# A change to a kernel

A Trainium2 kernel in raw Bass. Each change is traced through the code before it is run; then its result is given, and at the end why.

## The inputs

From the reference program:

~~~python
D_MODEL = 1024
BATCH = 1
SEQ = 256
DEPTH = 2
N_A_LAYERS = max(1, DEPTH // 2)
N_B_LAYERS = DEPTH - N_A_LAYERS
RMS_EPS = 1e-6
NEG_INF = -1e30
MLSTM_HEADS = 4
MLSTM_V_DIM = D_MODEL // MLSTM_HEADS
MLSTM_QK_DIM = MLSTM_V_DIM // 2
MLSTM_CHUNK = 64
GATE_SOFTCAP = 15.0
NSA_HEADS = 16
NSA_HEAD_DIM = D_MODEL // NSA_HEADS
NSA_KV_GROUPS = 4
NSA_GROUP_SIZE = NSA_HEADS // NSA_KV_GROUPS
CMP_BLOCK = 32
CMP_STRIDE = 16
SEL_BLOCK = 64
SEL_TOPK = 16
WINDOW = 512
Q_BLOCK = 128
FORCED_SCORE = 1e6
ROPE_THETA = 500000.0
ROPE_DIM = NSA_HEAD_DIM // 4
MOE_GROUPS = 4
MOE_EXPERTS_PER_GROUP = 8
MOE_EXPERTS = MOE_GROUPS * MOE_EXPERTS_PER_GROUP
MOE_TOPK = 2
MOE_HIDDEN = D_MODEL // 4
kernel_name = 'yoco_mlstm_nsa_hier_moe'
~~~

The reference program's inputs, by name, type and shape:

~~~text
x: float32 [1, 256, 1024]
mlstm_norm: float32 [1, 1024]
mlstm_w_in: float32 [1, 1024, 3080]
mlstm_gate_bias: float32 [1, 8]
mlstm_head_norm: float32 [1, 1024]
mlstm_w_out: float32 [1, 1024, 1024]
kv_norm: float32 [1024]
kv_w: float32 [1024, 1536]
cmp_pe_k: float32 [32, 64]
cmp_w1_k: float32 [2048, 64]
cmp_w2_k: float32 [64, 64]
cmp_pe_v: float32 [32, 64]
cmp_w1_v: float32 [2048, 64]
cmp_w2_v: float32 [64, 64]
nsa_norm: float32 [1, 1024]
nsa_w_q: float32 [1, 1024, 1072]
nsa_w_out: float32 [1, 1024, 1024]
moe_norm: float32 [2, 1024]
moe_w_group: float32 [2, 1024, 4]
moe_b_group: float32 [2, 4]
moe_w_router: float32 [2, 1024, 32]
moe_b_router: float32 [2, 32]
moe_w_gate: float32 [2, 32, 1024, 256]
moe_w_up: float32 [2, 32, 1024, 256]
moe_w_down: float32 [2, 32, 256, 1024]
final_norm: float32 [1024]
~~~

## The kernel

This version passes the check below. Parts that the changes do not touch are left out, as marked.

~~~python
from contextlib import ExitStack
import numpy as np
import concourse.bass as bass
from concourse import mybir
P = 128
D = 1024
S = 256
T = S // P
KT = D // P
EPS = 1e-6
NEG = -1e30
MH, MDK, MDV = 4, 128, 256
SOFTCAP = 15.0
NGATE = 2 * MH
O_GATES = 2 * MH * MDK + 2 * MH * MDV
NH, DH, NG = 16, 64, 4
# ... lines 17 to 25 left out
NE = MG * ME
# ... lines 27 to 29 left out
SLOTS = 2 * S
# ... lines 31 to 34 left out
LC = 512
LOAD = KT * LC
RING = 6
L_A, L_AOUT = 0, 6
L_MOE = (8, 64)
L_KV0, L_CMP, L_KV1, L_Q, L_NOUT = 56, 57, 58, 60, 62
N_LOADS = 112
# ... lines 42 to 48 stand in the diff
    LANDED.append(_count[_n % RING])
def constants():
    f32 = np.float32
# ... lines 52 to 68 left out
        "before": row < col, "ones": np.ones((P, P)), "iota": np.tile(np.arange(SLOTS), (P, 1)),
# ... lines 70 to 75 left out
    at, place = 0, {}
    for name, a in parts.items():
        place[name] = (at, at + a.shape[1])
        at += a.shape[1]
    return np.ascontiguousarray(np.concatenate([np.asarray(a, f32) for a in parts.values()], 1)), place
def build(nc, x, mlstm_norm, mlstm_w_in, mlstm_gate_bias, mlstm_head_norm, mlstm_w_out, kv_norm, kv_w,
# ... lines 82 to 88 stand in the diff
    with ctx:
        def sb(name, shape, dt=fp32):
# ... lines 91 to 103 stand in the diff
            return const[:, place[name][0]:place[name][1]]
# ... lines 105 to 109 left out
        G_A, G_HEAD, G_KV, G_Q, G_MOE = 0, 1, 2, 3, 4
# ... lines 111 to 122 left out
        def cut(a, b, shape=None, parts=P):
            v = area[0:parts, a:b]
            if shape:
                v = v.rearrange(shape[0], **shape[1])
            return v
        qkT = cut(0, 2048, ("p (u t) -> p u t", {"t": S}))
        vA = cut(2048, 4096, ("p (t h v) -> p t h v", {"t": T, "h": MH}))
        og = cut(4096, 6144, ("p (t h v) -> p t h v", {"t": T, "h": MH}))
        EA = cut(6144, 6912, ("p (b n) -> p b n", {"b": 2}))
        PA = cut(6912, 7680, ("p (b n) -> p b n", {"b": 2}))
        gA = [cut(7680 + i * S, 7680 + (i + 1) * S, parts=MH) for i in range(8)]
# ... lines 134 to 141 left out
        KV = cut(0, 3072, ("p (t u n) -> p t u n", {"t": T, "u": 6}))
        QT = cut(3072, 7168, ("p (a r j t) -> p a r j t", {"a": 2, "r": 2, "j": HG}))
        KTn = cut(7168, 8192, ("p (b a t) -> p b a t", {"b": 2, "a": 2}))
        QN = cut(8192, 10240, ("p (t a j r d) -> p t a j r d", {"t": T, "a": 2, "j": HG, "r": 2}))
# ... lines 146 to 161 left out
        nmax = sb("nmax", [P, NBUF, 2])
# ... lines 163 to 169 stand in the diff
        hid = cut(8448, 8704)
        hidT = cut(8704, 8960, ("p (f n) -> p f n", {"f": FT}))
        g1, g2 = cut(8960, 9216), cut(9216, 9472)
        diag = cut(9472, 10496, ("p (t i n) -> p t i n", {"t": T, "i": 4}))
# ... lines 174 to 184 left out
        first = sb("first", [P, NE])
# ... lines 186 to 191 left out
        ex7 = [cut(11520 + 256 * i, 11520 + 256 * i + MAX_EXTRA * NE, ("p (x e) -> p x e", {"e": NE})) for i in range(3)]
        exr = [sb(f"exr{i}", [P, MAX_EXTRA]) for i in range(5)]
        gfin = cut(0, 1024)
# ... lines 195 to 200 stand in the diff
        gfin_in = sem("gfin_in")
        out_done = sem("out_done")
        h_ready = sem("h_ready")
        sq_ready = sem("sq_ready")
        ms_ready = sem("ms_ready")
        rstd_ready = sem("rstd_ready")
        xs_ready = sem("xs_ready")
        xt_done = sem("xt_done")
        xt_ready = sem("xt_ready")
        dve_step = sem("dve_step")
        act_step = sem("act_step")
        const_ready = sem("const_ready")
        dve_final = sem("dve_final")
        terms = sem("terms")
        neghalf_ready = sem("neghalf_ready")
        mgate_done, mgate_ready, mgateT_done, tanh_ready = map(sem, ("mgate_done", "mgate_ready", "mgateT_done", "tanh_ready"))
        logf_ready, am_ready, col_done, col_ready = map(sem, ("logf_ready", "am_ready", "col_done", "col_ready"))
        em_ready = sem("em_ready")
        projA_read = sem("projA_read")
        og_ready = sem("og_ready")
        eA_done, eA_ready, sA_done, pA_ready, numA_done = map(sem, ("eA_done", "eA_ready", "sA_done", "pA_ready", "numA_done"))
        ssA_ready, uA_ready, powA_ready, hsA_ready, hsT_done, hsT_ready = map(sem, (
            "ssA_ready", "uA_ready", "powA_ready", "hsA_ready", "hsT_done", "hsT_ready"))
        projN_read = sem("projN_read")
        ngate_done, ngate_exp, ngate_read = map(sem, ("ngate_done", "ngate_exp", "ngate_read"))
        cT_done, cT_ready, c1_ready, c1_exp, c1s_ready, c2_done, c2_ready, kcT_done, kcT_ready = map(sem, (
# ... lines 227 to 230 left out
        sN_done, mN_ready, eN_ready, pN_ready, ptN_done, ptN_v, ptN_a, oN_done, oN_read = map(sem, (
# ... lines 232 to 234 left out
        sel_ready, diag_ready, bcast_done, bcast_ready, table_ready = map(sem, (
            "sel_ready", "diag_ready", "bcast_done", "bcast_ready", "table_ready"))
        gather_done, gather_v, gather_a, pad_ready = map(sem, ("gather_done", "gather_v", "gather_a", "pad_ready"))
        win_ready, silu_ready, hid_ready, hT_done, hT_ready, y_v, y_a, gt_ready, comb_done = map(sem, (
            "win_ready", "silu_ready", "hid_ready", "hT_done", "hT_ready", "y_v", "y_a", "gt_ready", "comb_done"))
        extra = [{n: sem(f"x_{n}{layer}") for n in ("step", "table", "w", "win", "up", "silu", "hid", "hT_done",
# ... lines 241 to 245 left out
        def columns(n):
            return ring[:, n % RING, :].rearrange("p (k c) -> p k c", k=KT)
        def pair_up(n):
            return ring[:, n % RING, :].rearrange("p (r k f) -> p r k f", r=2, k=KT)
        def pair_down(n):
# ... lines 251 to 256 stand in the diff
            for t in range(T):
# ... lines 258 to 262 left out
            def load(n, src):
                if n >= RING:
                    sp.wait_ge(used, 2 * (n - RING + 1))
                sp.dma_start(columns(n), src).then_inc(load_in[n % RING], 16)
            def load_moe(layer):
                base = L_MOE[layer]
                def turn(i):
                    for j in range(TURN):
                        e = (i * TURN + j) * 2
                        for m, w in enumerate((moe_w_gate, moe_w_up, moe_w_down)):
                            n = base + 3 * j + m
                            sp.wait_ge(used, 2 * (n - RING + 1) + 2 * RING * i)
                            if m == 2:
                                src = w[layer, ds(e, 2)].rearrange("r (f p) d -> p r f d", p=P)
                                sp.dma_start(pair_down(n), src).then_inc(load_in[n % RING], 16)
                            else:
                                src = w[layer, ds(e, 2)].rearrange("r (p k) f -> p r (k f)", k=KT)
# ... lines 280 to 322 left out
        def _(pool):
# ... lines 324 to 333 left out
                               neghalf[:, :], ALU.pow).then_inc(powA_ready, 1)
# ... lines 335 to 345 stand in the diff
            rms(4)
        @block.scalar
        def _(act):
# ... lines 349 to 364 left out
            for dst, src in smalls:
                act.dma_start(dst, src).then_inc(small_in, 16)
            def squares(n):
                for t in range(T):
                    if n == 0:
                        act.wait_ge(x_in[t], 16)
                    else:
# ... lines 372 to 378 stand in the diff
            act.wait_ge(act_step, 2)
# ... lines 380 to 388 stand in the diff
            for hd in range(MH):
# ... lines 390 to 392 left out
                act.activation(EA[:, hd % 2, 0:S], bank[hd % 2][:, 0:S], ACT.Exp, bias=a_col[:, 0, hd:hd + 1]).then_inc(eA_ready, 1)
                act.activation(EA[:, hd % 2, S:S + P], bank[hd % 2][:, S:S + P], ACT.Exp, bias=a_col[:, 1, hd:hd + 1]).then_inc(eA_ready, 1)
            for hd in range(MH):
                for t in range(T):
# ... lines 397 to 404 stand in the diff
                act.activation(one[5][:, :], one[4][:, :], ACT.Exp).then_inc(route_exp2, 1)
                for k in range(1, KT, 2):
                    act.wait_ge(gather_done, KT * layer + k + 1)
                    act.activation(Xs[:, k, 0:SLOTS], bank[k % 4][:, :], ACT.Copy,
                                   scale=gains[:, G_MOE + layer, k:k + 1]).then_inc(gather_a, 1)
# ... lines 410 to 414 left out
                def window(i, j, first):
                    if not first:
                        act.wait_ge(used, base + 6 * (j - 2) + 4 + 6 * TURN * i)
                    for r in range(2):
                        start = act.value_load(table[0:1, ds((i * TURN + j) * 2 + r, 1)], min_val=0, max_val=SLOTS)
                        act.activation(xwin[:, j % 2, r, :, :], Xs[:, :, ds(start, WIN)], ACT.Copy).then_inc(win_ready, 1)
                def turn(i, first=False, last=False):
                    for j in range(TURN):
                        if not (last and j == TURN - 1):
                            window(i, j + 1, first and j + 1 < 2)
                        at = base + 6 * j + 6 * TURN * i
# ... lines 426 to 440 left out
                with act.If(n_top > WIN):
                    act.wait_ge(q["table"], 1)
                    act.wait_ge(comb_done, p0 + PAIRS)
                    def again(j):
                        start = act.value_load(table[0:1, ds(j + T_XFIRST, 1)], min_val=0, max_val=SLOTS)
                        act.activation(xwin[:, 0, 0, :, :], Xs[:, :, ds(start, WIN)], ACT.Copy).then_inc(q["win"], 1)
# ... lines 447 to 449 left out
                        act.activation(hidT[:, :, 0:WIN], bank[7][:, 0:FT * P].rearrange("p (f n) -> p f n", f=FT)[:, :, 0:WIN], ACT.Copy).then_inc(q["hT"], 1)
                    again(0)
                    with act.Fori(1, MAX_EXTRA) as j:
# ... lines 453 to 466 stand in the diff
                    dst, src = KTn[:, 1, :, :], bank[1][:, :]
                else:
                    dst, src = QT[DH:P, (i - 2) // 2, 1, 2 * (i % 2):2 * (i % 2) + 2, :], bank[i % 4][DH:P, :]
                act.activation(dst, src.rearrange("p (a t) -> p a t", a=2), ACT.Copy).then_inc(qkT_a, 1)
# ... lines 471 to 481 left out
            def evac(u):
# ... lines 483 to 486 left out
                act.activation(PTn[:, u % 4, 0:n], bank[2 + u % 2][:, 0:n], ACT.Copy).then_inc(ptN_a, 1)
            exps(0)
            exps(1)
            for u in range(T * NH):
# ... lines 491 to 496 stand in the diff
        def _(dve):
# ... lines 498 to 502 left out
            def scale_rows(n):
                dve.wait_ge(sq_ready, T * (n + 1))
                dve.tensor_scalar(ms[:, :], sq[:, :], 1.0 / D, EPS, ALU.mult, ALU.add).then_inc(ms_ready, 1)
                dve.wait_ge(rstd_ready, n + 1)
                if n < 4:
                    for t in range(T):
                        dve.tensor_scalar(xs[:, t, :, :], h[:, t, :].rearrange("p (q k) -> p k q", k=KT),
                                          rstd[:, t:t + 1], None, ALU.mult).then_inc(xs_ready, 1)
            def evac_xT(done, gain_of):
                for b in range(4):
                    dve.wait_ge(xt_done, done + b + 1)
                    for i, g in enumerate(gain_of):
# ... lines 515 to 539 stand in the diff
            dve.tensor_copy(mask_kb[:, :], c("mask_k")).then_inc(const_ready, 1)
            ones_row = c("ones_s")[0:MH, :]
            dve.wait_ge(logf_ready, 1)
            step(dve.tensor_scalar(gA[3], gA[3], -1.0, None, ALU.mult))
            step(dve.tensor_tensor_scan(gA[4], ones_row, gA[3], 0.0, ALU.mult, ALU.add))
            step(dve.scalar_tensor_tensor(gA[5], gA[0], SOFTCAP, gA[4], ALU.mult, ALU.subtract))
# ... lines 546 to 553 stand in the diff
            for hd in range(MH):
                dve.wait_ge(eA_ready, 2 * hd + 2)
                dve.wait_ge(sA_done, hd + 1)
# ... lines 557 to 562 stand in the diff
            den = bank[3][:, 16:24].rearrange("p (t h) -> p t h", t=T)
# ... lines 564 to 567 left out
            dve.wait_ge(ssA_ready, T * MH)
# ... lines 569 to 575 left out
            for t in range(T):
                for hd in range(MH):
                    step(dve.scalar_tensor_tensor(tmpA[:, t, hd, :], og[:, t, hd, :], 1.0,
                                                  bank[4 + hd][:, t * MDV:(t + 1) * MDV], ALU.add, ALU.mult))
# ... lines 580 to 585 stand in the diff
                                  gains[:, G_HEAD, 2 * b:2 * b + 2].rearrange("p (k o) -> p k o", o=1).to_broadcast([P, 2, S]),
# ... lines 587 to 595 stand in the diff
                step(dve.tensor_tensor(key, vals, top.rearrange("p (t o) -> p t o", o=1).to_broadcast([P, T, n]), ALU.is_ge))
                step(dve.tensor_tensor(key, key, c("desc")[:, 0:n].rearrange("p (o n) -> p o n", o=1).to_broadcast([P, T, n]), ALU.mult))
                step(dve.tensor_reduce(one[9][:, :], key, AX.X, ALU.max))
                step(dve.tensor_tensor(onehot, key, one[9][:, :].rearrange("p (t o) -> p t o", o=1).to_broadcast([P, T, n]), ALU.is_ge))
# ... lines 600 to 605 stand in the diff
                first_max(lg[:, :, 0:MG], one[0][:, :], r4[0][:, :, :], r4[1][:, :, :], MG)
                dve.tensor_tensor(gexp[:, :, :], lg[:, :, 0:MG], one[0][:, :].rearrange("p (t o) -> p t o", o=1).to_broadcast([P, T, MG]),
                                  ALU.subtract).then_inc(route_sub, 1)
# ... lines 609 to 617 left out
                dve.tensor_tensor(one[4][:, :], one[2][:, :], one[1][:, :], ALU.subtract).then_inc(route_sub2, 1)
# ... lines 619 to 697 left out
            def extras(layer, q, weights_of):
# ... lines 699 to 733 left out
                def again(j):
                    at = [0]
# ... lines 736 to 754 left out
            dve.memset(cT[:, :, NG, :], 0.0).then_inc(dve_step, 1)
# ... lines 756 to 762 stand in the diff
                    rotate(KV[:, t, 2 * m, :].rearrange("p (g d) -> p g d", g=NG), t)
                else:
                    ins.then_inc(projN_read, 1)
            def rotate(x4, t):
# ... lines 767 to 772 left out
                dve.tensor_tensor(rb[:, :, HALF:ROPE], x4[:, :, 0:HALF], sin[:, :, HALF:ROPE], ALU.mult).then_inc(dve_step, 1)
# ... lines 774 to 779 stand in the diff
            for b in range(2):
                for half in range(2):
                    dve.wait_ge(cT_done, 2 * b + half + 1)
                    dve.tensor_copy(cT[:, b, 2 * half:2 * half + 2, :],
# ... lines 784 to 789 stand in the diff
# ... lines 790 to 793 left out
# ... lines 794 to 807 stand in the diff
            dve.tensor_tensor(kcn[:, :, 0:ROPE], ra, rb, ALU.add).then_inc(c2_ready, 1)
# ... lines 809 to 820 stand in the diff
                        step(dve.tensor_scalar(x4, src[:, r, :, :], float(DH) ** -0.5, None, ALU.mult))
# ... lines 822 to 827 left out
            for i in (0, 2, 3, 4, 5):
                dve.wait_ge(qkT_done, i + 1)
                if i == 0:
                    dst, src = KTn[:, 0, :, :], bank[0][:, :]
                else:
                    dst, src = QT[0:DH, (i - 2) // 2, 0, 2 * (i % 2):2 * (i % 2) + 2, :], bank[i % 4][0:DH, :]
                dve.tensor_copy(dst, src.rearrange("p (a t) -> p a t", a=2)).then_inc(qkT_v, 1)
# ... lines 835 to 865 left out
            def read_outputs(b):
                dve.wait_ge(oN_done, 4 * (b + 1))
                dve.tensor_copy(xT[0][:, 4 * (b % 2):4 * (b % 2) + 4, b // 2 * P:(b // 2 + 1) * P],
                                bank[4 + b % 2][:, :].rearrange("p (m t) -> p m t", m=4)).then_inc(oN_read, 1)
# ... lines 870 to 876 left out
            for u in range(T * NH):
# ... lines 878 to 880 left out
# ... lines 881 to 886 stand in the diff
# ... lines 887 to 890 left out
        def _(pe):
            mm = nc.tensor.matmul
            def transposes(src, n_ready, ready, done):
                pe.wait_ge(ready, n_ready)
                for b in range(4):
                    for k in (2 * b, 2 * b + 1):
                        for t in range(T):
# ... lines 898 to 912 stand in the diff
            for t in range(T):
                for k in range(KT):
                    ins = mm(bank[0][:, t * NGATE:(t + 1) * NGATE], xT[0][:, k, t * P:(t + 1) * P], w_mgate[:, k, :],
# ... lines 916 to 937 stand in the diff
                    ins = nc.tensor.transpose(bank[3][:, 8 * i + MH * t:8 * i + MH * (t + 1)], g[:, t * P:(t + 1) * P],
                                              ident[0:MH, 0:MH])
            ins.then_inc(col_done, 1)
            pe.wait_ge(const_ready, 3)
            sel = c("sel").rearrange("p (h m) -> p h m", h=MH)
            def exponents(hd):
# ... lines 944 to 946 left out
                mm(b[:, 0:S], sel[0:MH, hd, :], gA[6][:, 0:S], start=True, stop=True)
                mm(b[:, 0:P], ident_b[:, :], mask_kb[:, :], start=False, stop=True, skip_group_check=True)
                mm(b[:, S:S + P], sel[0:MH, hd, :], gA[6][:, P:S], start=True, stop=True)
                mm(b[:, S:S + P], ident_b[:, :], mask_kb[:, :], start=False, stop=True, skip_group_check=True).then_inc(eA_done, 1)
# ... lines 951 to 957 stand in the diff
                if hd:
                    pe.wait_ge(pA_ready, hd)
                mm(bank[2][:, 0:S], qkT[:, MH + hd, 0:P], qkT[:, hd, :], start=True, stop=True)
                mm(bank[2][:, S:S + P], qkT[:, MH + hd, P:S], qkT[:, hd, P:S], start=True, stop=True).then_inc(sA_done, 1)
                pe.wait_ge(pA_ready, hd + 1)
                p = PA[:, hd % 2, :]
                for t, tiles in ((0, [(0, 0)]), (1, [(P, 0), (S, 1)])):
# ... lines 965 to 967 left out
                    for n, (at, s) in enumerate(tiles):
                        ins = mm(bank[3][:, 16 + t * MH + hd:17 + t * MH + hd], p[:, at:at + P], ones[:, 0:1],
# ... lines 970 to 978 stand in the diff
                pe.wait_ge(xt_ready, (8, 20)[layer])
                for t in range(T):
                    for k in range(KT):
# ... lines 982 to 986 left out
                mm(bank[5][:, 0:NE], before, hot[2][:, 0, :], start=True, stop=True)
                mm(bank[5][:, NE:2 * NE], ones, hot[2][:, 0, :], start=True, stop=False)
                mm(bank[5][:, NE:2 * NE], before, hot[2][:, 1, :], start=False, stop=True)
# ... lines 990 to 1000 stand in the diff
                    mm(bank[6 + t][:, :], ones, diag[:, t, :, :].rearrange("p i n -> p (i n)"), start=True, stop=True).then_inc(bcast_done, 1)
# ... lines 1002 to 1082 left out
                        again(j)
# ... lines 1084 to 1090 stand in the diff
                    for g in (2 * half, 2 * half + 1):
                        for t in range(T):
                            ins = nc.tensor.transpose(bank[2 * b + half][0:DH, (g % 2) * S + t * P:(g % 2) * S + (t + 1) * P],
# ... lines 1094 to 1100 left out
            for b in range(2):
                w = ring[0:DH, L_CMP % RING, b * 2048:(b + 1) * 2048].rearrange("d (l f) -> d l f", l=CB)
                for l in range(CB):
# ... lines 1104 to 1117 stand in the diff
                                          kcn[:, 2 * a:2 * a + 2, :].rearrange("p g d -> p (g d)"), ident[0:NCMP, 0:NCMP])
            ins.then_inc(kcT_done, 1)
            for t in range(T):
                for k in range(KT):
                    ins = mm(bank[0][:, t * 64:t * 64 + NBR * NH], xT[1][:, k, t * P:(t + 1) * P], w_ngate[:, k, :],
# ... lines 1123 to 1129 stand in the diff
                if i >= 4:
                    pe.wait_ge((qkT_v, qkT_a)[i - 4], 1)
                if i == 2:
                    pe.wait_ge(projN_read, 14)
                for m in range(2):
                    for t in range(T):
                        if i < 2:
                            src = KV[:, t, 2 + 2 * i, m * P:(m + 1) * P]
                        else:
                            a, j = (i - 2) // 2, 2 * (i % 2) + m
                            src = QN[:, t, a, j, :, :].rearrange("p r d -> p (r d)")
# ... lines 1141 to 1203 left out
                turned(u)
# ... lines 1205 to 1211 stand in the diff
        'cmp_pe_k', 'cmp_w1_k', 'cmp_w2_k', 'cmp_pe_v', 'cmp_w1_v', 'cmp_w2_v', 'nsa_norm', 'nsa_w_q', 'nsa_w_out',
# ... lines 1213 to 1231 left out
~~~

## The check

Each version is built for the chip and then run in the instruction-level simulator with its race detector on. The run must end, and the outputs must be finite and agree with the reference within bounds. A version can fail by a data race, a semaphore race, a deadlock, NaN or inf, wrong values, a read of memory that it has not written, or a refusal by the build. The simulator fills memory that was never written with NaN and refuses most reads of bytes that still belong to an earlier tile.

## Change 1, to the kernel above

~~~diff
--- before.py
+++ after.py
@@ -42,7 +42,11 @@
 PAIRS = NE // 2
 TURN = 2
 TURNS = PAIRS // TURN
+AREA = 16384
 KEY = S
+SPLIT = list(range(L_A, L_AOUT + 2)) + [L_KV0, L_KV1, L_KV1 + 1, L_Q, L_Q + 1, L_NOUT, L_NOUT + 1]
+X_A, X_AOUT, X_KV, X_Q, X_NOUT = range(5)
+QUARTERS = 4
 LANDED, _count = [], [0] * RING
 for _n in range(N_LOADS):
     _count[_n % RING] += 2 if _n == L_CMP else 1
@@ -82,7 +86,7 @@
           cmp_pe_k, cmp_w1_k, cmp_w2_k, cmp_pe_v, cmp_w1_v, cmp_w2_v, nsa_norm, nsa_w_q, nsa_w_out,
           moe_norm, moe_w_group, moe_b_group, moe_w_router, moe_b_router, moe_w_gate, moe_w_up,
           moe_w_down, final_norm, consts, out, place, n_const):
-    fp32, bf16, i32 = mybir.dt.float32, mybir.dt.bfloat16, mybir.dt.int32
+    fp32, bf16, i32, fp32r = mybir.dt.float32, mybir.dt.bfloat16, mybir.dt.int32, mybir.dt.float32r
     ALU, ACT, AX = mybir.AluOpType, mybir.ActivationFunctionType, mybir.AxisListType
     ds = bass.ds
     ctx = ExitStack()
@@ -91,13 +95,30 @@
             return ctx.enter_context(nc.sbuf_tensor(name, shape, dt))
         def sem(name):
             return ctx.enter_context(nc.semaphore(name))
+        def twin(name, at, shape):
+            with ExitStack() as around:
+                if at:
+                    around.enter_context(nc.sbuf_tensor(f"before_{name}", [P, at], fp32))
+                return around.enter_context(nc.sbuf_tensor(name, [P] + shape, fp32r))
+        XS_AT = RING * LOAD
+        AREA_AT = XS_AT + T * D
+        ring_r = [twin(f"ring_r{i}", i * LOAD, [KT, LC]) for i in range(RING)]
+        xs_r = twin("xs_r", XS_AT, [T, KT, P])
+        hi_A, hi_N = twin("hi_A", AREA_AT + 11776, [KT, LC]), twin("hi_N", AREA_AT + 3072, [KT, LC])
+        xs_wide = twin("xs_wide", XS_AT, [KT, S])
+        x_lo_A, x_lo_kv = twin("x_lo_A", AREA_AT + 9728, [KT, S]), twin("x_lo_kv", AREA_AT + 14336, [KT, S])
+        x_hi_q, x_lo_q = twin("x_hi_q", AREA_AT + 10240, [KT, S]), twin("x_lo_q", AREA_AT + 12288, [KT, S])
+        x_hi, x_lo = (xs_wide, xs_wide, xs_wide, x_hi_q, xs_wide), (x_lo_A, x_lo_A, x_lo_kv, x_lo_q, x_lo_kv)
+        xg_hi = twin("xg_hi", AREA_AT + 5632, [T, KT, P])
+        Sel = twin("Sel", AREA_AT + 4608, [T, SLOTS])
+        ring = sb("ring", [P, RING, LOAD])
+        xs = sb("xs", [P, T, KT, P])
+        area = sb("area", [P, AREA])
         const = sb("const", [P, n_const])
-        ring = sb("ring", [P, RING, LOAD])
         h = sb("h", [P, T, D])
-        xs = sb("xs", [P, T, KT, P])
         xT = [sb(f"xT{i}", [P, KT, S]) for i in range(2)]
-        area = sb("area", [P, 16384])
         bank = [ctx.enter_context(nc.psum_tensor(f"bank{i}", [P, 512], fp32)) for i in range(8)]
+        A_BANK = (4, 4, 2, 4, 6, 4)
         C_BANK = (2, 3, 7)
         S_BANK = (0, 1, 6)
         def c(name):
@@ -163,7 +184,6 @@
         lsum = sb("lsum", [P, NBUF, 2])
         ncoef = sb("ncoef", [P, NBUF, 2])
         Xs = cut(0, 4608, ("p (k n) -> p k n", {"k": KT}))
-        Sel = cut(4608, 5632, ("p (t n) -> p t n", {"t": T}))
         Y = cut(5632, 7680, ("p (b n) -> p b n", {"b": 2}))
         GT = cut(7680, 8192, ("p (b n) -> p b n", {"b": 2}))
         sg = cut(8192, 8448)
@@ -195,6 +215,8 @@
         res = cut(1024, 3072, ("p (t n) -> p t n", {"t": T}))
         load_in = [sem(f"load_in{i}") for i in range(RING)]
         used = sem("used")
+        hi_ready, parts_ready, mid_used, xh_ready, xl_ready, xg_ready, xgl_ready = map(sem, (
+            "hi_ready", "parts_ready", "mid_used", "xh_ready", "xl_ready", "xg_ready", "xgl_ready"))
         x_in = [sem(f"x_in{t}") for t in range(T)]
         early_in = sem("early_in")
         small_in = sem("small_in")
@@ -251,6 +273,32 @@
             return ring[:, n % RING, :].rearrange("p (r f d) -> p r f d", r=2, f=FT)
         def arrived(eng, n, turn=0):
             eng.wait_ge(load_in[n % RING], 16 * LANDED[n] + 16 * turn)
+        def hi_of(i):
+            n = SPLIT[i]
+            return (hi_A if n < L_AOUT + 2 else hi_N), ring_r[n % RING]
+        KQ = KT // QUARTERS
+        def hi_quarter(act, i, q):
+            ks, n = slice(q * KQ, (q + 1) * KQ), SPLIT[i]
+            arrived(act, n)
+            if i and q % 2:
+                act.wait_ge(used, 2 * SPLIT[i - 1] + q // 2 + 1)
+            elif i:
+                act.wait_ge(mid_used, 2 * (i - 1) + q // 2 + 1)
+            act.activation(hi_of(i)[0][:, ks, :], columns(n)[:, ks, :], ACT.Copy).then_inc(hi_ready, 1)
+        def lo_quarter(dve, i, q):
+            ks, n = slice(q * KQ, (q + 1) * KQ), SPLIT[i]
+            dve.wait_ge(hi_ready, QUARTERS * i + q + 1)
+            dve.tensor_tensor(hi_of(i)[1][:, ks, :], columns(n)[:, ks, :], hi_of(i)[0][:, ks, :],
+                              ALU.subtract).then_inc(parts_ready, 1)
+        def x_quarters(eng, i, xt, lo, waits):
+            for q in range(QUARTERS):
+                ks = slice(q * KQ, (q + 1) * KQ)
+                if lo:
+                    eng.wait_ge(xh_ready, QUARTERS * i + q + 1)
+                    eng.tensor_tensor(x_lo[i][:, ks, :], xt[:, ks, :], x_hi[i][:, ks, :], ALU.subtract).then_inc(xl_ready, 1)
+                else:
+                    eng.wait_ge(*waits(q))
+                    eng.activation(x_hi[i][:, ks, :], xt[:, ks, :], ACT.Copy).then_inc(xh_ready, 1)
         block = ctx.enter_context(nc.Block())
         @block.sync
         def _(sp):
@@ -335,11 +383,11 @@
             rms(1)
             rms(2)
             pool.wait_ge(rstd_ready, 3)
+            pool.wait_ge(used, 2 * (L_Q + 2))
             pool.memset(QT[DH:P, :, 0, :, :], 0.0).then_inc(qpad_ready, 1)
             pool.wait_ge(qpad_ready, 1)
             pool.memset(QT[0:DH, :, 1, :, :], 0.0).then_inc(qpad_ready, 1)
             pool.wait_ge(qpad_ready, 2)
-            pool.wait_ge(used, 2 * (L_CMP + 1))
             pool.memset(PcT[:, :, :], 0.0).then_inc(cpad_ready, 1)
             pool.wait_ge(cpad_ready, 2)
             rms(3)
@@ -372,7 +420,14 @@
                         act.wait_ge(h_ready, 4 * n)
                     act.activation(xs[:, t, :, :].rearrange("p k q -> p (k q)"), h[:, t, :], ACT.Square,
                                    accum_out=sq[:, t:t + 1]).then_inc(sq_ready, 1)
+            def hi_all(i):
+                for q in range(QUARTERS):
+                    hi_quarter(act, i, q)
             squares(0)
+            act.wait_ge(xt_done, 4)
+            x_quarters(act, X_A, xT[0], False, lambda q: (xt_ready, q + 1))
+            hi_all(0)
+            hi_all(1)
             act.wait_ge(mgateT_done, 4)
             act.activation(gA[0], bank[1][0:MH, 0:S], ACT.Tanh, scale=1.0 / SOFTCAP).then_inc(act_step, 1)
             act.activation(gA[1], bank[1][0:MH, S:2 * S], ACT.Tanh, scale=1.0 / SOFTCAP).then_inc(act_step, 1)
@@ -380,9 +435,11 @@
             act.activation(gA[2], gA[1], ACT.Exp, scale=-SOFTCAP).then_inc(act_step, 1)
             act.wait_ge(act_step, 3)
             act.activation(gA[3], gA[2], ACT.Ln, bias=1.0).then_inc(logf_ready, 1)
+            for i in range(2, 6):
+                hi_all(i)
             for n in range(4):
-                act.wait_ge(used, 2 * 4 + n + 1)
-                act.activation(og[:, n % 2, n // 2 * 2:n // 2 * 2 + 2, :], bank[4 + n][:, :].rearrange("p (h v) -> p h v", h=2),
+                act.wait_ge(used, 2 * (5 + n // 2))
+                act.activation(og[:, n % 2, n // 2 * 2:n // 2 * 2 + 2, :], bank[A_BANK[4 + n // 2] + n % 2][:, :].rearrange("p (h v) -> p h v", h=2),
                                ACT.Tanh, scale=0.5).then_inc(og_ready, 1)
             act.wait_ge(col_ready, 2)
             act.activation(em_col[:, :, :], em_col[:, :, :], ACT.Exp, scale=-1.0).then_inc(em_ready, 1)
@@ -397,8 +454,15 @@
                     act.wait_ge(numA_done, hd + 1)
                     act.activation(tmpA[:, t, hd, :], bank[4 + hd][:, t * MDV:(t + 1) * MDV], ACT.Square,
                                    accum_out=ssA[:, t, hd:hd + 1]).then_inc(ssA_ready, 1)
+                hi_quarter(act, 6, hd)
+            act.wait_ge(hsT_done, 4)
+            x_quarters(act, X_AOUT, xT[0], False, lambda q: (hsT_ready, q + 1))
+            hi_all(7)
             def moe(layer):
                 squares(2 * layer + 1)
+                for t in range(T):
+                    act.wait_ge(xs_ready, T * (2 * layer + 2) + t + 1)
+                    act.activation(xg_hi[:, t, :, :], xs[:, t, :, :], ACT.Copy).then_inc(xg_ready, 1)
                 act.wait_ge(route_sub, layer + 1)
                 act.activation(gexp[:, :, :], gexp[:, :, :], ACT.Exp).then_inc(route_exp, 1)
                 act.wait_ge(route_sub2, layer + 1)
@@ -453,14 +517,23 @@
                         again(j)
             moe(0)
             squares(2)
+            act.wait_ge(xt_done, 12)
+            x_quarters(act, X_KV, xT[0], False, lambda q: (xt_ready, 8 + 2 * q + 1))
+            hi_all(8)
+            hi_all(9)
             act.wait_ge(c1_ready, 1)
             act.activation(c1e[:, :], c1[:, :], ACT.Exp, scale=-1.0).then_inc(c1_exp, 1)
             act.wait_ge(c1_ready, 2)
             act.activation(c1e[:, :], c1[:, :], ACT.Exp, scale=-1.0).then_inc(c1_exp, 1)
+            hi_all(10)
+            act.wait_ge(used, 2 * (L_CMP + 1))
+            x_quarters(act, X_Q, xT[1], False, lambda q: (xt_ready, 16))
+            hi_all(11)
             act.wait_ge(ngate_done, 1)
             act.activation(ngate[:, :, :, :].rearrange("p t h b -> p t (h b)"),
                            bank[0][:, 0:2 * 64].rearrange("p (t n) -> p t n", t=T)[:, :, 0:NBR * NH],
                            ACT.Exp, scale=-1.0).then_inc(ngate_exp, 1)
+            hi_all(12)
             for i in range(1, 6):
                 act.wait_ge(qkT_done, i + 1)
                 if i == 1:
@@ -491,6 +564,9 @@
                 if u + 2 < T * NH:
                     exps(u + 2)
                 evac(u)
+            x_quarters(act, X_NOUT, xT[0], False, lambda q: (oN_read, 3 + q // 2))
+            hi_all(13)
+            hi_all(14)
             moe(1)
             squares(4)
         @block.vector
@@ -515,25 +591,34 @@
                         dve.tensor_tensor(xT[i][:, 2 * b:2 * b + 2, :], bank[b][:, :].rearrange("p (k t) -> p k t", k=2),
                                           gains[:, g, 2 * b:2 * b + 2].rearrange("p (k o) -> p k o", o=1).to_broadcast([P, 2, S]),
                                           ALU.mult).then_inc(xt_ready, 1)
+            def lo_all(i):
+                for q in range(QUARTERS):
+                    lo_quarter(dve, i, q)
             scale_rows(0)
             dve.wait_ge(early_in, 16 * N_EARLY)
             evac_xT(0, [G_A])
+            x_quarters(dve, X_A, xT[0], True, None)
+            lo_all(0)
             dve.wait_ge(mgate_done, 1)
             dve.tensor_tensor(gpre[:, :, :], bank[0][:, 0:T * NGATE].rearrange("p (t n) -> p t n", t=T),
                               b_mgate[:, :].rearrange("p (o n) -> p o n", o=1).to_broadcast([P, T, NGATE]),
                               ALU.add).then_inc(mgate_ready, 1)
             def evac_projA(u):
-                dve.wait_ge(used, u + 1)
-                src = bank[4 + u % 4][:, :].rearrange("p (a n) -> p a n", a=2)
-                if u < 2:
-                    ins = dve.tensor_copy(qkT[:, 2 * u:2 * u + 2, :], src)
-                elif u < 4:
-                    ins = dve.tensor_scalar(qkT[:, 2 * u:2 * u + 2, :], src, float(MDK) ** -0.5, None, ALU.mult)
-                else:
-                    ins = dve.tensor_copy(vA[:, u % 2, 2 * (u // 2 - 2):2 * (u // 2 - 2) + 2, :], src)
-                ins.then_inc(projA_read, 1)
-            for u in range(4):
-                evac_projA(u)
+                dve.wait_ge(used, 2 * u + 2)
+                for hd in range(MH if u < 2 else 0):
+                    dst, src = qkT[:, MH * u + hd, :], bank[4 + hd][:, u * S:(u + 1) * S]
+                    if u == 0:
+                        ins = dve.tensor_copy(dst, src)
+                    else:
+                        ins = dve.tensor_scalar(dst, src, float(MDK) ** -0.5, None, ALU.mult)
+                    ins.then_inc(projA_read, 1)
+                for t in range(T if u >= 2 else 0):
+                    dve.tensor_copy(vA[:, t, 2 * (u - 2):2 * (u - 2) + 2, :],
+                                    bank[A_BANK[u] + t][:, :].rearrange("p (a n) -> p a n", a=2)).then_inc(projA_read, 1)
+            lo_all(1)
+            evac_projA(0)
+            lo_all(2)
+            evac_projA(1)
             dve.wait_ge(small_in, 16 * N_SMALL)
             dve.tensor_copy(ident_b[:, :], ident).then_inc(const_ready, 1)
             dve.tensor_copy(mask_qb[:, :], c("mask_q")).then_inc(const_ready, 1)
@@ -546,8 +631,10 @@
             step(dve.tensor_tensor_scan(gA[6], ones_row, gA[5], 0.0, ALU.mult, ALU.max))
             step(dve.tensor_tensor(gA[7], gA[4], gA[6], ALU.add))
             dve.tensor_scalar(gA[6], gA[6], -1.0, None, ALU.mult).then_inc(am_ready, 1)
-            for u in range(4, 8):
+            for u in (2, 3):
+                lo_all(u + 1)
                 evac_projA(u)
+            lo_all(5)
             dve.wait_ge(col_done, 1)
             dve.tensor_copy(a_col[:, :, :], bank[3][:, 0:8].rearrange("p (t h) -> p t h", t=T)).then_inc(col_ready, 1)
             dve.tensor_copy(em_col[:, :, :], bank[3][:, 8:16].rearrange("p (t h) -> p t h", t=T)).then_inc(col_ready, 1)
@@ -557,6 +644,8 @@
                 if hd >= 2:
                     dve.wait_ge(numA_done, hd - 1)
                 dve.tensor_tensor(PA[:, hd % 2, :], bank[2][:, 0:S + P], EA[:, hd % 2, :], ALU.mult).then_inc(pA_ready, 1)
+            for q in range(3):
+                lo_quarter(dve, 6, q)
             dve.wait_ge(og_ready, 4)
             dve.wait_ge(em_ready, 1)
             dve.wait_ge(numA_done, MH)
@@ -580,6 +669,7 @@
                     q = MDV // KT
                     dve.tensor_scalar(xs[:, t, :, hd * q:(hd + 1) * q], tmpA[:, t, hd, :].rearrange("p (q k) -> p k q", k=KT),
                                       cA[:, t, hd:hd + 1], None, ALU.mult).then_inc(hsA_ready, 1)
+            lo_quarter(dve, 6, 3)
             for b in range(4):
                 dve.wait_ge(hsT_done, b + 1)
                 dve.tensor_tensor(xT[0][:, 2 * b:2 * b + 2, :], bank[b][:, :].rearrange("p (k t) -> p k t", k=2),
@@ -587,9 +677,11 @@
                                   ALU.mult).then_inc(hsT_ready, 1)
             def add_out(first):
                 for u in range(4):
-                    dve.wait_ge(used, 2 * first + u + 1)
+                    dve.wait_ge(used, 2 * (first + u // 2) + 2)
                     rows = h[:, u % 2, u // 2 * LC:(u // 2 + 1) * LC]
                     dve.tensor_tensor(rows, bank[4 + u][:, :], rows, ALU.add).then_inc(h_ready, 1)
+            x_quarters(dve, X_AOUT, xT[0], True, None)
+            lo_all(7)
             add_out(L_AOUT)
             def first_max(vals, top, onehot, key, n):
                 step(dve.tensor_reduce(top, vals, AX.X, ALU.max))
@@ -600,6 +692,9 @@
             def moe(layer):
                 scale_rows(2 * layer + 1)
                 evac_xT((4, 12)[layer], [G_MOE + layer])
+                for t in range(T):
+                    dve.wait_ge(xg_ready, T * layer + t + 1)
+                    dve.tensor_tensor(xs_r[:, t, :, :], xs[:, t, :, :], xg_hi[:, t, :, :], ALU.subtract).then_inc(xgl_ready, 1)
                 dve.wait_ge(route_done, layer + 1)
                 step(dve.tensor_tensor(lg[:, :, :], bank[4][:, 0:128].rearrange("p (t n) -> p t n", t=T)[:, :, 0:NR],
                                        b_route[:, layer:layer + 1, :].to_broadcast([P, T, NR]), ALU.add))
@@ -756,7 +851,7 @@
             steps[0] += 1
             def evac_kv(m, t):
                 n = (L_KV0, L_KV1, L_KV1 + 1)[m]
-                dve.wait_ge(used, 2 * n + t + 1)
+                dve.wait_ge(used, 2 * n + 2)
                 ins = dve.tensor_copy(KV[:, t, 2 * m:2 * m + 2, :], bank[(4, 4, 6)[m] + t][:, :].rearrange("p (u n) -> p u n", u=2))
                 if m:
                     step(ins)
@@ -774,6 +869,8 @@
                 steps[0] += 3
                 dve.wait_ge(dve_step, steps[0])
                 dve.tensor_tensor(x4[:, :, 0:ROPE], ra, rb, ALU.add).then_inc(projN_read, 1)
+            x_quarters(dve, X_KV, xT[0], True, None)
+            lo_all(8)
             for t in range(T):
                 evac_kv(0, t)
             dve.wait_ge(dve_step, steps[0])
@@ -784,6 +881,7 @@
                                     bank[2 * b + half][0:DH, :].rearrange("p (g t) -> p g t", g=2)).then_inc(cT_ready, 1)
             dve.wait_ge(cT_done, 5)
             dve.tensor_copy(cT[:, :, NG, 0:CB], bank[6][0:DH, 0:2 * CB].rearrange("p (b l) -> p b l", b=2)).then_inc(cT_ready, 1)
+            lo_all(9)
             for b in range(2):
                 dve.wait_ge(used, 2 * L_CMP + b + 1)
                 if b:
@@ -794,14 +892,15 @@
                 step(dve.tensor_scalar(c1e[:, :], c1e[:, :], 1.0, None, ALU.add))
                 step(dve.reciprocal(c1e[:, :], c1e[:, :]))
                 dve.tensor_tensor(c1s[b][:, :], c1[:, :], c1e[:, :], ALU.mult).then_inc(c1s_ready, 1)
-            for m in (1, 2):
-                for t in range(T):
-                    evac_kv(m, t)
+            lo_all(10)
+            for t in range(T):
+                evac_kv(1, t)
+            x_quarters(dve, X_Q, xT[1], True, None)
             dve.wait_ge(c2_done, 1)
             step(dve.tensor_copy(kcn[:, :, :], bank[0][0:NCMP, 0:NG * DH].rearrange("p (g d) -> p g d", g=NG)))
             bc = lambda name: c(name)[0:NCMP, :].rearrange("p (o n) -> p o n", o=1).to_broadcast([NCMP, NG, ROPE])
             ra, rb = rope_a[0:NCMP, :, :], rope_b[0:NCMP, :, :]
-            dve.wait_ge(projN_read, 6)
+            dve.wait_ge(projN_read, 4)
             step(dve.tensor_tensor(ra, kcn[:, :, 0:ROPE], bc("ccos"), ALU.mult))
             step(dve.tensor_tensor(rb[:, :, 0:HALF], kcn[:, :, HALF:ROPE], bc("csin")[:, :, 0:HALF], ALU.mult))
             step(dve.tensor_tensor(rb[:, :, HALF:ROPE], kcn[:, :, 0:HALF], bc("csin")[:, :, HALF:ROPE], ALU.mult))
@@ -809,12 +908,16 @@
             dve.wait_ge(c2_done, 2)
             dve.wait_ge(cpad_ready, 1)
             dve.tensor_copy(vcn[0:NCMP, :, :], bank[1][0:NCMP, 0:NG * DH].rearrange("p (g d) -> p g d", g=NG)).then_inc(c2_ready, 1)
+            lo_all(11)
+            dve.wait_ge(c2_ready, 1)
+            for t in range(T):
+                evac_kv(2, t)
             dve.wait_ge(kcT_done, 1)
             dve.tensor_copy(kcT[:, :, :], bank[2][:, 0:2 * NCMP].rearrange("p (a n) -> p a n", a=2)).then_inc(kcT_ready, 1)
-            dve.wait_ge(c2_ready, 1)
+            lo_all(12)
             for u in range(2):
                 for t in range(T):
-                    dve.wait_ge(used, 2 * (L_Q + u) + t + 1)
+                    dve.wait_ge(used, 2 * (L_Q + u) + 2)
                     src = bank[4 + 2 * u + t][:, :].rearrange("p (r j d) -> p r j d", r=2, j=HG)
                     for r in range(2):
                         x4 = QN[:, t, u, :, r, :]
@@ -881,6 +984,9 @@
                 if u % 8 == 3 and u > 8:
                     read_outputs(u // 8 - 1)
             read_outputs(3)
+            x_quarters(dve, X_NOUT, xT[0], True, None)
+            lo_all(13)
+            lo_all(14)
             add_out(L_NOUT)
             moe(1)
             scale_rows(4)
@@ -898,15 +1004,25 @@
                             last = nc.tensor.transpose(bank[b][:, (k % 2) * S + t * P:(k % 2) * S + (t + 1) * P],
                                                        src[:, t, k, :], ident)
                     last.then_inc(done, 1)
-            def rows(n, xt, b, free=None):
-                w = columns(n)
-                arrived(pe, n)
-                for t in range(T):
-                    if free:
-                        free(t)
-                    for k in range(KT):
-                        ins = mm(bank[b + t][:, :], xt[:, k, t * P:(t + 1) * P], w[:, k, :], start=(k == 0), stop=(k == KT - 1))
-                    ins.then_inc(used, 1)
+            def split_steps(i, x, each):
+                for k in range(KT):
+                    if k % KQ == 0:
+                        pe.wait_ge(xl_ready, QUARTERS * x + k // KQ + 1)
+                        pe.wait_ge(parts_ready, QUARTERS * i + k // KQ + 1)
+                    ins = each(k)
+                    if k % KQ == KQ - 1:
+                        ins.then_inc(used if k // KQ % 2 else mid_used, 1)
+            def rows(i, x, b, free=None):
+                w_hi, w_lo = hi_of(i)
+                def each(k):
+                    for t in range(T):
+                        if free and k == 0:
+                            free(t)
+                        at = slice(t * P, (t + 1) * P)
+                        for m, (xp, w) in enumerate(((x_hi[x], w_hi), (x_hi[x], w_lo), (x_lo[x], w_hi))):
+                            ins = mm(bank[b + t][:, :], xp[:, k, at], w[:, k, :], start=(k == 0 and m == 0), stop=(k == KT - 1 and m == 2))
+                    return ins
+                split_steps(i, x, each)
             pe.wait_ge(early_in, 16 * N_EARLY)
             transposes(xs, 2, xs_ready, xt_done)
             pe.wait_ge(xt_ready, 4)
@@ -916,22 +1032,24 @@
                              start=(k == 0), stop=(k == KT - 1))
             ins.then_inc(mgate_done, 1)
             for u in range(2):
-                arrived(pe, u)
-                w = columns(u)
-                for hd in range(MH):
-                    for k in range(KT):
-                        ins = mm(bank[4 + 2 * u + hd // 2][:, (hd % 2) * S:(hd % 2 + 1) * S], w[:, k, hd * P:(hd + 1) * P], xT[0][:, k, :],
-                                 start=(k == 0), stop=(k == KT - 1))
-                    if hd % 2:
-                        ins.then_inc(used, 1)
+                w_hi, w_lo = hi_of(u)
+                def heads_step(k):
+                    for hd in range(MH):
+                        at = slice(hd * P, (hd + 1) * P)
+                        for m, (w, xp) in enumerate(((w_hi, x_hi[X_A]), (w_lo, x_hi[X_A]), (w_hi, x_lo[X_A]))):
+                            ins = mm(bank[4 + hd][:, u * S:(u + 1) * S], w[:, k, at], xp[:, k, :],
+                                     start=(k == 0 and m == 0), stop=(k == KT - 1 and m == 2))
+                    return ins
+                split_steps(u, X_A, heads_step)
                 if u == 0:
                     pe.wait_ge(mgate_ready, 1)
                     for i in range(2):
                         for t in range(T):
                             nc.tensor.transpose(bank[1][0:MH, i * S + t * P:i * S + (t + 1) * P],
                                                 gpre[:, t, i * MH:(i + 1) * MH], ident).then_inc(mgateT_done, 1)
-            for u in range(2, 6):
-                rows(u, xT[0], 4 + 2 * (u % 2), lambda t: pe.wait_ge(projA_read, 2 * (u - 2) + t + 1))
+            rows(2, X_A, A_BANK[2])
+            for u in range(3, 6):
+                rows(u, X_A, A_BANK[u], lambda t: pe.wait_ge(projA_read, 12 if u == 5 else 8))
             pe.wait_ge(am_ready, 1)
             for i, g in enumerate((gA[5], gA[7])):
                 for t in range(T):
@@ -951,7 +1069,7 @@
             exponents(0)
             pe.wait_ge(col_ready, 2)
             pe.wait_ge(og_ready, 4)
-            pe.wait_ge(projA_read, 8)
+            pe.wait_ge(projA_read, 12)
             for hd in range(MH):
                 if hd + 1 < MH:
                     exponents(hd + 1)
@@ -970,9 +1088,8 @@
                                  start=(n == 0), stop=(n == t))
                 ins.then_inc(numA_done, 1)
             transposes(xs, T * MH, hsA_ready, hsT_done)
-            pe.wait_ge(hsT_ready, 4)
             for u in range(2):
-                rows(L_AOUT + u, xT[0], 4 + 2 * u)
+                rows(6 + u, X_AOUT, 4 + 2 * u)
             def moe(layer):
                 g = G_MOE + layer
                 transposes(xs, 2 * (2 * layer + 2), xs_ready, xt_done)
@@ -990,11 +1107,14 @@
                 mm(bank[5][:, 2 * NE:3 * NE], ones, hot[2][:, 0, :], start=True, stop=False)
                 mm(bank[5][:, 2 * NE:3 * NE], ones, hot[2][:, 1, :], start=False, stop=True).then_inc(rank_done, 1)
                 pe.wait_ge(sel_ready, 2 * (layer + 1))
+                pe.wait_ge(xgl_ready, T * (layer + 1))
                 for k in range(KT):
                     if k >= 4:
                         pe.wait_ge(*((gather_a, 4 * layer + (k - 4) // 2 + 1) if k % 2 else (gather_v, 4 * layer + (k - 4) // 2 + 1)))
                     for t in range(T):
-                        ins = mm(bank[k % 4][:, :], xs[:, t, k, :], Sel[:, t, :], start=(t == 0), stop=(t == T - 1))
+                        for m, rows_of in enumerate((xg_hi, xs_r)):
+                            ins = mm(bank[k % 4][:, :], rows_of[:, t, k, :], Sel[:, t, :], start=(t == 0 and m == 0),
+                                     stop=(t == T - 1 and m == 1))
                     ins.then_inc(gather_done, 1)
                 pe.wait_ge(diag_ready, 4 * T * (layer + 1))
                 for t in range(T):
@@ -1084,7 +1204,7 @@
             moe(0)
             transposes(xs, 6, xs_ready, xt_done)
             pe.wait_ge(xt_ready, 16)
-            rows(L_KV0, xT[0], 4)
+            rows(8, X_KV, 4)
             pe.wait_ge(projN_read, 2)
             for b in range(2):
                 for half in range(2):
@@ -1104,14 +1224,14 @@
                     ins = mm(bank[6 + b][0:DH, 0:(NG + 1) * NCMP].rearrange("p (g n) -> p g n", g=NG + 1), w[:, l, :],
                              cT[:, b, :, l:l + CS * (NCMP - 1) + 1:CS], start=(l == 0), stop=(l == CB - 1))
                 ins.then_inc(used, 1)
-            rows(L_KV1, xT[0], 4)
+            rows(9, X_KV, 4)
             for b in range(2):
                 pe.wait_ge(c1s_ready, b + 1)
                 for g in range(NG):
                     ins = mm(bank[b][0:NCMP, g * DH:(g + 1) * DH], c1s[b][:, g * NCMP:(g + 1) * NCMP], w_cmp2[:, b, :],
                              start=True, stop=True)
                 ins.then_inc(c2_done, 1)
-            rows(L_KV1 + 1, xT[0], 6)
+            rows(10, X_KV, 6)
             pe.wait_ge(c2_ready, 2)
             for a in range(2):
                 ins = nc.tensor.transpose(bank[2][:, a * NCMP:(a + 1) * NCMP],
@@ -1123,7 +1243,7 @@
                              start=(k == 0), stop=(k == KT - 1))
             ins.then_inc(ngate_done, 1)
             for u in range(2):
-                rows(L_Q + u, xT[1], 4 + 2 * u, lambda t: pe.wait_ge(projN_read, 2 * u + t + 3))
+                rows(11 + u, X_Q, 4 + 2 * u, lambda t: pe.wait_ge(projN_read, 2 * u + t + 3))
             pe.wait_ge(kcT_ready, 1)
             pe.wait_ge(ngate_exp, 1)
             for i in range(6):
@@ -1205,7 +1325,7 @@
             outputs(T * NH // 2 - 1)
             pe.wait_ge(oN_read, 4)
             for u in range(2):
-                rows(L_NOUT + u, xT[0], 4 + 2 * u)
+                rows(13 + u, X_NOUT, 4 + 2 * u)
             moe(1)
 N_EARLY, N_SMALL = 4, 19
 _INS = ['x', 'mlstm_norm', 'mlstm_w_in', 'mlstm_gate_bias', 'mlstm_head_norm', 'mlstm_w_out', 'kv_norm', 'kv_w',
~~~

### Trace

1. Hunks in the diff's order.
- Constants: AREA, SPLIT (15 loads: 0..7, 56, 58..63), X_* indices, QUARTERS = 4.
- Allocation: `ring`, `xs`, `area` move to the front. fp32r twins overlay them: ring_r, xs_r, xs_wide, hi_A, hi_N, x_lo_A, x_lo_kv, x_hi_q, x_lo_q, xg_hi, Sel. A_BANK is added.
- Semaphores: hi_ready, parts_ready, mid_used, xh_ready, xl_ready, xg_ready, xgl_ready.
- Helpers: hi_quarter, lo_quarter, x_quarters.
- Pool: the `used` wait moves ahead of the QT memsets, with value 2*(L_Q+2).
- ACT: high parts throughout; og reads A_BANK; moe gains an xg_hi copy that waits on xs_ready.
- DVE: low parts; evac_projA per load; `used` waits by pairs; the third KV evacuation moves later; moe gains a subtract into xs_r.
- PE: split_steps and rows issue three products; heads_step uses banks 4..7 by halves; the gather uses two products after an xgl_ready wait.

2. Twin addresses, in fp32 elements. ring ends at 6*4096 = 24576, which is XS_AT. xs takes 2048, so AREA_AT = 26624. Inside area: Sel 4608..5632, xg_hi 5632..7680, x_lo_A 9728..11776, hi_A 11776..15872, hi_N 3072..7168, x_hi_q 10240..12288, x_lo_q 12288..14336, x_lo_kv 14336..16384. All stay within 16384. Each fill tensor is released before the real tensors are allocated, so the total does not grow.

3. Counts of `used`. split_steps has KQ = 2. At k = 1 it increments mid_used, at k = 3 used, at k = 5 mid_used, at k = 7 used: two `used` per load, as before. For hi_quarter at i = 1, q = 0 waits mid_used 1, q = 1 waits used 1, q = 2 waits mid_used 2, and q = 3 waits used 2. Each is the matching quarter of load 0, so hi_A is not overwritten early. At i = 14, q = 3 it waits used 2*62+2 = 126, the end of load 62.

4. hi_N lies exactly over QT (3072..7168). Could Pool's memset of QT hit hi_N while it is in use? `pool.wait_ge(used, 2 * (L_Q + 2))` is 124, reached when load 61 has been multiplied, and hi_all(12) has finished by then. That wait also covers PcT's old 116.
The wait on `cpad_ready` 1 before the vcn copy needs an increment before Pool stops at 124. That increment stands in left-out lines, so nothing is concluded from it.

5. X_A on ACT: `act.wait_ge(xt_done, 4)` ensures that the PE has finished reading xs before xs_wide is written. Quarter q waits xt_ready q+1, and evac_xT with one gain increments once per b. X_KV waits 8+2q+1 = 9, 11, 13, 15: two gains per b, with xT[0] first. These agree. DVE's low part waits xh_ready 4i+q+1, and PE waits xl_ready 4x+k//2+1. The order holds.

6. Banks 4..7 in the first two loads. PE for u = 1 writes `bank[4 + hd][:, u * S:(u + 1) * S]`, columns 256..511, once parts_ready reaches 5. DVE's `evac_projA(0)` reads columns 0..255 of the same banks after used 2, behind lo_all(1). Does anything hold u = 1 back until those reads are done? heads_step has no projA_read wait, and none stands in the u loop.
The bytes are disjoint but the bank and quadrants are the same. The Trainium skill (PSUM page) says that two engines on one bank and quadrant collide at any columns. This is a possible bank conflict, dependent on timing. Whether the detector judges by bank or by bytes is not shown.

7. Later projections. u = 2 goes to banks 2, 3. u = 3 waits projA_read 8, which is both evacuations of four heads. u = 4 goes to banks 6, 7 and also waits 8. u = 5 in banks 4, 5 waits 12 = 8 + 2 + 2, so u = 3 has been read. ACT's og reads wait used 10 and 12, for loads 4 and 5. PE then waits og_ready 4 and projA_read 12 before banks 2 and 4 to 7 are reused. Consistent.

8. A_OUT. hi_quarter(6, hd) needs load 5 finished, and it is. lo_quarter on DVE covers q = 0..2 before the scale work and q = 3 after it. ACT does quarter 3 after hd = 3's squares, which need numA_done 4; DVE reaches its q = 3 without blocking ACT. x_quarters for X_AOUT waits hsT_done 4 and then hsT_ready q+1. add_out waits 2*(6+u//2)+2 = 14, 16. h_ready reaches 4.

9. moe(0). ACT runs squares(1), whose wait is h_ready 4, so sq_ready reaches 4. DVE runs scale_rows(1): sq_ready 4, rstd_ready 2, then two `then_inc(xs_ready, 1)`. Counts of xs_ready: scale_rows(0) brings 2, scale_rows(1) 4, scale_rows(2) 6, scale_rows(3) 8. scale_rows(4) is excluded by `if n < 4`. PE agrees: `transposes(xs, 2 * (2 * layer + 2), xs_ready, xt_done)` waits 4 at layer 0 and 8 at layer 1.

10. The new ACT line is `act.wait_ge(xs_ready, T * (2 * layer + 2) + t + 1)`. At layer 0, t = 0 it is 2*2+0+1 = 5, and at t = 1 it is 6. At layer 1 the values are 9 and 10. Could 5 arrive by another route? The two rows that this copy needs bring the count to 3 and 4. The fifth increment belongs to scale_rows(2), which DVE issues only after its moe(0).
DVE in moe(0) does evac_xT and then `dve.wait_ge(xg_ready, T * layer + t + 1)`, which is xg_ready 1. Only the ACT copy behind the wait for 5 increments xg_ready. So ACT waits for DVE's later norm and DVE waits for ACT's copy: a closed cycle. At layer 1, 9 would exceed even the total of 8.

11. PE in this state: it transposes, then computes the routing once xt_ready reaches 8. It then halts on the rank inputs or sel_ready, which DVE cannot deliver. PE never increments xs_ready in the printed code. Pool has done rms(1) and waits in rms(2) for ms_ready 3, also DVE's. No engine frees the cycle.

12. Remaining places. The gather reads xg_hi and xs_r after xgl_ready T*(layer+1), and all subtracts precede it. The third KV evacuation waits c2_ready 1 and used 120; RoPE on kcn waits projN_read 4, reached by evac_kv(0) and evac_kv(1). The DVE order needs high parts for i = 10 and 11 (loads 59 and 60), which ACT supplies in order. No second cycle shows here.

13. Weighing. The bank sharing in step 6 comes earlier in time, but it depends on overlap and on how the detector counts banks. The wait for xs_ready 5 in moe(0) can be met on no schedule, since only four increments precede it. The forecast is that the run stops with ACT on xs_ready and DVE on xg_ready.

Verdict before the run: it deadlocks (chance of passing: 2 in 100).

### Result

The version failed with a data race.

~~~text
PsumBankConflict: PSUM bank conflict (core 0): DVE READ(bank4) and the earlier PE WRITE(bank4) both use PSUM bank 4, partitions 0-31, and nothing orders them: the earlier instruction is PE instruction #157 and engine DVE is only synchronized with PE instructions through #128.
Prior Instruction I-3283 :  PE Matmult wait:S[parts_ready]>=6 out=[dt.float32@bank4_set+256:[[512, 128], [1, 256]]] in=[dt.float32r@xs_wide_set+512:[[2048, 128], [1, 256]], dt.float32r@hi_A_set+1024:[[4096, 128], [1, 128]]] start_tensor_calc=False stop_tensor_calc=False tile_size=(128, 128) tile_position=(0, 0) 
Current Instruction I-1642 : DVE TensorCopy wait:S[used]>=2 out=[dt.float32@area_set:[[16384, 128], [1, 256]]] in=[dt.float32@bank4_set:[[512, 128], [1, 256]]]  update:S[projA_read]++1
  Fi
~~~

## Trying a fix

Step 6 found it: PE #157 (`parts_ready` 6, `bank4+256`) is load 1, k = 2; DVE's `evac_projA(0)`, waiting `used` 2, is synchronized only through #128. PE must wait `projA_read` 4 before load 1. Step 10's wait needs `2 * layer + 1`: counts 3, 4, 7, 8.

~~~diff
--- before.py
+++ after.py
@@ -462,5 +462,5 @@
                 squares(2 * layer + 1)
                 for t in range(T):
-                    act.wait_ge(xs_ready, T * (2 * layer + 2) + t + 1)
+                    act.wait_ge(xs_ready, T * (2 * layer + 1) + t + 1)
                     act.activation(xg_hi[:, t, :, :], xs[:, t, :, :], ACT.Copy).then_inc(xg_ready, 1)
                 act.wait_ge(route_sub, layer + 1)
@@ -1041,4 +1041,6 @@
                                      start=(k == 0 and m == 0), stop=(k == KT - 1 and m == 2))
                     return ins
+                if u:
+                    pe.wait_ge(projA_read, MH)
                 split_steps(u, X_A, heads_step)
                 if u == 0:
~~~

The four reads of load 0 now precede every write of load 1 in banks 4 to 7. DVE reaches them after `lo_all(1)`, which needs only load 0's `used` and `mid_used` counts, so no cycle forms. The ACT copy waits for exactly the rows it reads. No space is added. The main risk is a conflict or overlap hidden so far, for example between a twin and a tensor declared in left-out lines. Chance of passing: 80 in 100.

The patched version passed the check.

The run confirms that both edits together pass; neither was tested alone, and the patched version was not run on a chip. `pe.wait_ge(projA_read, MH)` orders the shared banks and cures the fault. It gives up the overlap of load 1's matmuls with DVE's reads of load 0. The forecast's "needs only load 0's `used` and `mid_used` counts" is false: `hi_quarter` also calls `arrived(act, n)`, so load 1 must have landed.

## Why change 1 failed

The deciding rule is the message's: same bank, same partitions, no order. The Trainium skill's PSUM page also orders by bank and quadrant, whatever the columns. Before the change each load had whole banks: load 0 in 4 and 5, load 1 in 6 and 7.

A chip could be harmed: the page measures collisions at disjoint columns, with wrong reads and status 1004, when the accesses overlap.

The trace in hindsight. Step 6 found the pair but left it at "possible bank conflict, dependent on timing" and "Whether the detector judges by bank or by bytes is not shown". Step 13 then ranked it below the deadlock. What the check faults is a missing order, whether or not the accesses overlap in time. From the end of load 0's matmuls to the end of load 1's, PE waits only on `mgate_ready`, `xl_ready` and `parts_ready`, and DVE issues all the increments that these waits need before `evac_projA(0)`. So the order is missing on every schedule, and it falls well before `moe(0)`.

Step 10's cycle holds on recount: `xs_ready` is 4 after `scale_rows(1)`, while ACT waits for 5. The patched version does not have it. The first run reported the race, and no run had the deadlock alone.

Step 7's counts hold, but its "Consistent" covered loads 2 to 5 only.

To carry over. When two results share a PSUM bank and quadrant at different columns, check that waits order the second one's matmuls against the other engine's read of the first, either wholly after it or wholly before it; disjoint columns do not help. Rank such a missing order by where it falls in the run, ahead of a later certain deadlock.
